# A change to a kernel

A Trainium2 kernel in Tile. Each change is traced through the code before it is run; then its result is given, and at the end why.

## The inputs

From the reference program:

~~~python
D_MODEL = 1024
BATCH = 1
SEQ = 1024
DEPTH = 1
CTX_LEN = 256
GRID_W = 64
RET_HEADS = 4
RET_DK = 128
RET_DV = 128
RET_QK = RET_HEADS * RET_DK
RET_V = RET_HEADS * RET_DV
DIFF_HEADS = 4
DIFF_HD = 64
DIFF_DV = 2 * DIFF_HD
DIFF_QK = DIFF_HEADS * 2 * DIFF_HD
DIFF_V = DIFF_HEADS * DIFF_DV
MIX_WIDTH = RET_V + DIFF_V
IN_COLS = 2 * RET_QK + 2 * RET_V + 2 * DIFF_QK + DIFF_V
D_FF = 2816
CONV_WIDTH = 3
CHUNK = 128
Q_BLOCK = 128
ROPE_BASE = 10000.0
EPS = 1e-6
GN_EPS = 1e-5
N_MOD = 6
kernel_name = "hybrid_retention_diffattn_dit_layer"
_drawn_inputs = setup_inputs
def setup_inputs(seed: int = 0) -> dict:
    key = jax.random.key(seed)
    ks = jax.random.split(key, 20)
    f32 = jnp.float32
    D = D_MODEL
    a = 5.0 + jnp.arange(RET_HEADS, dtype=f32)
    base_logit = jnp.log(2.0 ** a - 1.0)
    return {
        "x": jax.random.normal(ks[0], (BATCH, SEQ, D), f32),
        "c": jax.random.normal(ks[1], (BATCH, D), f32),
        "ctx": jax.random.normal(ks[2], (BATCH, CTX_LEN, D), f32),
        "c_ctx": jax.random.normal(ks[3], (D,), f32),
        "w_mod": jax.random.normal(ks[4], (DEPTH, D, N_MOD * D), f32) * (0.5 * D ** -0.5),
        "b_mod": jax.random.normal(ks[5], (DEPTH, N_MOD * D), f32) * 0.02,
        "norm1_g": 1.0 + 0.02 * jax.random.normal(ks[6], (DEPTH, D), f32),
        "w_in": jax.random.normal(ks[7], (DEPTH, D, IN_COLS), f32) * D ** -0.5,
        "ret_decay_logit": base_logit[None, None, :] + 0.1 * jax.random.normal(ks[8], (DEPTH, 2, RET_HEADS), f32),
        "ret_gn_g": 1.0 + 0.02 * jax.random.normal(ks[9], (DEPTH, 2, RET_V), f32),
        "diff_lambda": 0.1 * jax.random.normal(ks[10], (DEPTH, 4, DIFF_HD), f32),
        "diff_subln_g": 1.0 + 0.02 * jax.random.normal(ks[11], (DEPTH, DIFF_V), f32),
        "w_out": jax.random.normal(ks[12], (DEPTH, MIX_WIDTH, D), f32) * MIX_WIDTH ** -0.5,
        "norm2_g": 1.0 + 0.02 * jax.random.normal(ks[13], (DEPTH, D), f32),
        "w_up": jax.random.normal(ks[14], (DEPTH, D, 2 * D_FF), f32) * D ** -0.5,
        "conv_w": jax.random.normal(ks[15], (DEPTH, CONV_WIDTH, 2 * D_FF), f32) * CONV_WIDTH ** -0.5,
        "conv_b": 0.02 * jax.random.normal(ks[16], (DEPTH, 2 * D_FF), f32),
        "w_down": jax.random.normal(ks[17], (DEPTH, D_FF, D), f32) * D_FF ** -0.5,
        "final_g": 1.0 + 0.02 * jax.random.normal(ks[18], (D,), f32),
    }
def setup_inputs(seed=0):
    import zlib
    import numpy as np
    out = dict(_drawn_inputs(seed))
    spreads = {}
    factors = {'norm1_g': 6.214,
     'ret_gn_g': 8.0,
     'diff_lambda': 5.072,
     'diff_subln_g': 8.0,
     'norm2_g': 8.0,
     'conv_b': 8.0,
     'final_g': 2.903}
    for name, (base, spread) in spreads.items():
        noise = np.random.default_rng([zlib.crc32(name.encode()), seed]).standard_normal(out[name].shape)
        drawn = base * np.exp(spread * noise) if base else spread * noise
        out[name] = __import__('jax').numpy.asarray(drawn.astype(out[name].dtype))
    for name, factor in factors.items():
        out[name] = (out[name] * factor).astype(out[name].dtype)
    return out
~~~

## The kernel

This version passes the check below. Parts that the changes do not touch are left out, as marked.

~~~python
import itertools
from contextlib import ExitStack, nullcontext
import concourse.bass as bass
import concourse.tile as tile
from concourse import mybir
from concourse._compat import with_exitstack
F32 = mybir.dt.float32
F32R = mybir.dt.float32r
BF16 = mybir.dt.bfloat16
AF = mybir.ActivationFunctionType
ALU = mybir.AluOpType
AX = mybir.AxisListType
PSUM = bass.MemoryType.PSUM
DRAM = bass.MemoryType.DRAM
P = 128
D = 1024
KD = D // P
L = 1024
NT = L // P
# ... lines 20 to 23 left out
H = 4
# ... lines 25 to 42 left out
K_Q = K_REL + 2 * H * P
K_M = K_Q + 2 * H * P
K_K = K_M + 2 * P
NCONST = K_K + 2 * H
# ... lines 47 to 54 left out
OPS = dict(S="scores", M="least", E="exp", R="ratio", C="combine", T="turn", K="turned", V="values", O="out", Q="square", f="rstd", n="norm", Y="final", h="high", l="low")
# ... lines 56 to 58 left out
def r32(ap):
    return ap.bitcast(F32)
# ... lines 61 to 77 left out
):
    nc = tc.nc
    mm = nc.tensor.matmul
    kp = ctx.enter_context(tc.tile_pool(name="kp", bufs=1))
    edge = ctx.enter_context(tc.tile_pool(name="edge", bufs=1, side="right"))
    dr = ctx.enter_context(tc.tile_pool(name="dr", bufs=1, space=DRAM))
# ... lines 84 to 90 left out
    mhalf = kp.tile([P, 32], F32, name="mhalf")
    nc.vector.memset(mhalf, -0.5)
    ones = kp.tile([P, P], F32, name="ones")
    nc.vector.memset(ones, 1.0)
    def rsqrt(out_ap, in_ap, mul, eps, n):
        nc.vector.tensor_scalar(out=out_ap, in0=in_ap, scalar1=mul, scalar2=eps, op0=ALU.mult, op1=ALU.add)
        nc.gpsimd.tensor_tensor(out=out_ap, in0=out_ap, in1=mhalf[:, :n], op=ALU.pow)
    def order_only(ins, before):
        tc.add_manual_dep(ins, before.name, mybir.DependencyInfo(mybir.DependencyClass.NoSync, mybir.DependencyReason.DATA), reason="order")
    def in_order(start, engines=FORCE):
        last = {}
        for ins in nc.cur_bb.bb.instructions[start:]:
            if ins.engine not in engines:
                continue
            if ins.engine in last:
                order_only(ins, last[ins.engine])
            last[ins.engine] = ins
    def passes(ps, lt, rt, first, last, more=False):
        lh, ll = lt
        rh, rl = rt
# ... lines 111 to 113 left out
    rk_d = [dr.tile([P, L], F32, name=f"rk{h}") for h in range(H)]
    kvg_d = [dr.tile([P, H, 3, 2, P], F32, name=f"kvg{g}") for g in range(NKT // 2)]
    mod_d = [dr.tile([8, P, P], F32, name=f"mod{i}") for i in range(4)]
    part_d = [dr.tile([16, 32, 32], F32, name=f"part{i}") for i in range(4)]
    row_d = [dr.tile([32, 32], F32, name=f"row{i}") for i in range(4)]
    dq_d = [dr.tile([64, 2, 2, L], F32, name=f"dq{h}") for h in range(H)]
    dk_d = [dr.tile([64, 2, 2, LK], F32, name=f"dk{h}") for h in range(H)]
    dv_d = dr.tile([LK, 512], F32, name="dvd")
    x1_d = [dr.tile([P, D], F32, name=f"x1d{t}") for t in range(NT)]
# ... lines 123 to 131 stand in the diff
    nlam = kp.tile([P, 1], F32, name="nlam")
    subg = kp.tile([P, 2, H], F32, name="subg")
    aload = ctx.enter_context(ExitStack())
    with ExitStack() as p1:
        pctx = p1.enter_context(ExitStack())
        first = ExitStack()
        xr = first.enter_context(tc.tile_pool(name="xr", bufs=1, side="right"))
        hp = p1.enter_context(tc.tile_pool(name="hp", bufs=1))
        psx = p1.enter_context(ExitStack())
        pst = psx.enter_context(tc.tile_pool(name="pst1", bufs=3, space=PSUM, side="right"))
# ... lines 142 to 145 left out
        banks = dict(mm=itertools.cycle([ps_b] * 3 + [ps_a] * 2))
# ... lines 147 to 150 left out
        ev = p1.enter_context(tc.tile_pool(name="ev", bufs=2))
        wp = p1.enter_context(tc.tile_pool(name="wp", bufs=5))
        hT = [[hp.tile([P, KD, 512], F32R, name=f"hT{a}{i}") for i in range(2)] for a in range(2)]
        xs0 = [xr.tile([P, D], F32, name=f"xs{t}") for t in range(4)]
# ... lines 155 to 159 left out
        def split_slice(src, pool, spare=False):
            raw = ev.tile([P, 2, 512], F32, name="raw", tag="xhl") if spare else wr.tile([P, 2, 512], F32, name="raw")
            newest_raw[:] = newest_raw[-1:] + [nc.sync.dma_start(out=raw, in_=src)]
            if spare:
                order_only(newest_raw[1].ins, newest_raw[0].ins)
            whi = pool.tile([P, 2, 512], F32R, name="whi")
            wlo = pool.tile([P, 2, 512], F32R, name="wlo")
            high_parts.append(nc.scalar.copy(whi, raw))
            low_parts.append(nc.vector.tensor_tensor(out=wlo, in0=raw, in1=r32(whi), op=ALU.subtract))
            return whi, wlo
        last_low = []
        def stream_parts(b):
            sl = []
            def more():
                kk = len(sl)
                sl.append(split_slice(w_in[b][:, 2 * kk : 2 * kk + 2, :], m2p if (b, kk) in ((5, 1), (2, 3)) else wp, (b, kk) == (4, 3)))
                if (b, kk) == (1, 3):
                    last_low.append(low_parts[-1])
            def get(k, c0, c1):
                return tuple(t[:, k % 2, c0:c1] for t in sl[k // 2])
            return get, more
        def stream_block(b):
            get, more = stream_parts(b)
            for _ in range(KD // 2):
                more()
            return get
        rp = p1.enter_context(tc.tile_pool(name="rp", bufs=1))
        late = p1.enter_context(ExitStack())
        wr = late.enter_context(tc.tile_pool(name="wr", bufs=2))
# ... lines 189 to 197 left out
        def load_kv(h, g, nm, s0):
            kv = rt.tile([P, 2, 2, P], F32, name=nm, bufs=4)
# ... lines 200 to 203 left out
        def dv_row(c):
            return dv_d[c * P : (c + 1) * P, :].rearrange("p (h e) -> p h e", h=H)
        class Pair:
            def __init__(self, n):
                self.h, self.g = divmod(n, NT // 2)
                self.k = rt.tile([P, 2, P], F32, name="rk")
# ... lines 210 to 212 left out
            def score(self):
# ... lines 214 to 216 left out
                self.qq = rt.tile(over, F32, name="qq")
                nc.gpsimd.tensor_tensor(out=self.qq, in0=q.unsqueeze(2).to_broadcast(over), in1=qd[:, self.h].unsqueeze(1).to_broadcast(over), op=ALU.mult)
# ... lines 219 to 221 left out
                self.sc = rt.tile(over, F32, name="sc")
                nc.vector.tensor_tensor(out=self.sc, in0=pc.unsqueeze(2).to_broadcast(over), in1=dec[:, self.h].unsqueeze(1).to_broadcast(over), op=ALU.mult)
            def output(self, s):
                if s == 0:
                    self.po = tr_tile([P, 2, 2, P], "po")
                for d in range(2):
                    mm(self.po[:, s, d, :], self.sc[:, s, d, :], self.v[:, s, :], start=True, stop=False)
                    mm(self.po[:, s, d, :], self.qq[:, s, d, :], states_at[self.h][d][:, 2 * self.g + s, :], start=False, stop=True)
            def squares(self):
                self.o = rt.tile([P, 2, 2, P], F32, name="o")
                nc.scalar.copy(self.o, self.po)
                jk = rt.tile([P, P], BF16, name="jk")
                self.ss = rt.tile([P, 4], F32, name="ss")
# ... lines 235 to 241 stand in the diff
                    nc.vector.scalar_tensor_tensor(out=o, in0=o, scalar=self.ss[:, i : i + 1], in1=gn[:, i % 2, self.h * P : (self.h + 1) * P], op0=ALU.mult, op1=ALU.mult)
                self.y = rt.tile([P, 2, P], F32, name="y")
                nc.gpsimd.tensor_tensor(out=self.y, in0=self.o[:, :, 0, :], in1=self.o[:, :, 1, :], op=ALU.add)
                last_y[:] = [nc.gpsimd.tensor_tensor(out=self.y, in0=self.y, in1=self.sg, op=ALU.mult)]
            def turn(self, behind=None):
                pt = tr_tile([P, 2, P], "pyt")
                for s in range(2):
                    ins = nc.tensor.transpose(pt[:, s, :], self.y[:, s, :], ident)
# ... lines 250 to 264 stand in the diff
            one = [(0, 0, (0, 1)), (1, 0, (1, 0))]
            for g in range(1, 5):
                one += [(0, g, (0, 1) if g < 4 else (0,)), (1, 5 - g, (1, 0) if g < 4 else (1,))]
            seq = [(h, *step) for h in heads for step in one]
            kvs = []
            def load_until(n):
                for i in range(len(kvs), min(n, len(seq))):
                    h, d, g, _ = seq[i]
                    kvs.append(kvs[-1] if g == 0 and d == 1 else load_kv(h, g, "kvs", 0))
            def scaled_keys(i):
                h, d = seq[i][:2]
                ks = rt.tile([P, 2, P], F32, name="ks")
                keyed.append(nc.scalar.activation(ks, kvs[i][:, 0], AF.Copy, scale=kd[:, h, d : d + 1]))
                return ks
            load_until(4)
            yield
            ahead = scaled_keys(0)
            for i, (h, d, g, cs) in enumerate(seq):
                if i % len(one) == 0:
                    states_at[h] = [rt.tile([P, NT, P], F32, name=f"S{e}") for e in range(2)]
# ... lines 285 to 289 left out
                pu = tr_tile([P, 2, P], "pu")
                for c in cs:
                    mm(pu[:, c, :], ks[:, c, :], kv[:, 1, c, :], start=True, stop=True)
                for c in cs:
                    made[d] += 1
                    k = made[d] if made[d] >= 0 else NT - 1
                    dst = states_at[h][d][:, NT - 1 - k if d else k, :]
                    if last[d] is None:
                        nc.vector.tensor_copy(dst, pu[:, c, :])
                    else:
# ... lines 300 to 310 stand in the diff
            pairs, more = {}, states((2, 3))
            for n in range(-2, n_pairs + 3):
                if n + 2 < n_pairs:
                    pairs[n + 2] = Pair(n + 2)
                if n == -2:
                    continue
                if n + 1 < n_pairs:
                    pairs[n + 1].score()
                forming = per_head <= n < 3 * per_head
                if n == per_head - 1 or forming and n % 2 == 0:
                    next(more)
                yield
                if 0 <= n < n_pairs:
                    pairs[n].output(0)
                yield
                if forming:
                    next(more)
                yield
                if n == n_pairs + 2:
                    for _ in range(4):
                        yield
                    pairs[n - 3].turn(newest[0])
                elif n >= 3:
                    pairs[n - 3].turn()
# ... lines 335 to 341 stand in the diff
                    weight_sum(last_y[0])
                if forming:
                    next(more)
                yield
                yield
        side = {"g": iter(()), "rate": 0.0, "due": 0.0}
        def tick():
            side["due"] += side["rate"]
            while side["due"] >= 1.0:
                side["due"] -= 1.0
# ... lines 352 to 357 left out
        def natural(wget, lhs, tiles, finish):
            for t in tiles:
                pt = mm_tile("pn")
                for k in range(KD):
                    ins = passes(pt, lhs(t, k), wget(k, 0, 512), k == 0, k == KD - 1)
                    tick()
                stops.append(ins)
                finish(t, pt)
        def store_to(dst, func=AF.Copy, scale=1.0, c0=0, center=False):
            def fin(t, pt):
                st = ev.tile([P, 4, P], F32, name="st")
                nc.scalar.activation(st.rearrange("p h e -> p (h e)"), pt, func, scale=scale)
                if center:
# ... lines 371 to 373 left out
                    nc.vector.tensor_tensor(out=st, in0=st, in1=mu.unsqueeze(2).to_broadcast([P, 4, P]), op=ALU.subtract)
                nc.sync.dma_start(out=dst(c0 + t), in_=st)
            return fin
        def split_store(src, dst, eng=nc.vector):
            n = src.shape[-1]
            hl = ev.tile([P, 2, 512], F32R, name="xhl")
            nc.scalar.copy(hl[:, 0, :n], src)
            eng.tensor_tensor(out=hl[:, 1, :n], in0=src, in1=r32(hl[:, 0, :n]), op=ALU.subtract)
            nc.sync.dma_start(out=dst.rearrange("p m a l -> (p m) a l"), in_=r32(hl[:, :, :n]))
        def rotated(pt, dst, rtab, blk, scale, col0, h, hf, eng=nc.vector):
            if dst is None and hf == 0:
# ... lines 385 to 387 left out
            if dst is None:
                turned_q[h, hf] = xa
            xb = ev.tile([P, 512], F32, name="xb")
            halves = [nc.scalar.activation(xb[q : q + 64, :], pt[64 - q : P - q, :], AF.Copy, scale=scale) for q in (0, 64)]
            cs, sn = rtab[hf][:, 0, :], rtab[hf][:, 1, :]
            newest_read[:] = [nc.vector.scalar_tensor_tensor(out=xa, in0=pt, scalar=scale, in1=cs, op0=ALU.mult, op1=ALU.mult)]
            turned_by = eng.tensor_tensor(out=xb, in0=xb, in1=sn, op=ALU.mult)
            if eng is nc.gpsimd:
                first_turned.append(turned_by)
            both = nc.vector.tensor_tensor(out=xa, in0=xa, in1=xb, op=ALU.add)
            rotations.append((halves, newest_read[0], both))
# ... lines 399 to 401 left out
            elif dst is not None:
                nc.sync.dma_start(out=dst[h][:, c0 : c0 + 512], in_=xa)
            return xa
        def natural_copy(xa, h, hf):
# ... lines 406 to 409 left out
            key_copies.append(nc.scalar.copy(st, pk))
            for i in range(2):
                nc.sync.dma_start(out=kvg_d[1 + 2 * hf + i][:, h, 0], in_=st[:, 2 * i : 2 * i + 2, :])
        def transposed(wget, dst, rtab, blk, scale, col0, order, nat=False, eng=nc.vector):
            todo = None
            for h, hf in order:
                pt = mm_tile("pl")
                for k in range(KD):
                    newest[:] = [passes(pt, wget(k, h * P, (h + 1) * P), tuple(hT[a][hf][:, k, :] for a in range(2)), k == 0, k == KD - 1)]
# ... lines 419 to 421 left out
                xa = rotated(pt, dst, rtab, blk, scale, col0, h, hf, eng)
# ... lines 423 to 425 left out
        def modulations2():
            def load(n):
                wt = m2p.tile([P, D], F32, name="wm2", bufs=4)
# ... lines 429 to 432 left out
            for n in range(4 * KD + 3):
                if n < 4 * KD:
                    wts.append(load(n))
                i, k = divmod(n - 3, KD)
                if k == 0 and n >= 3:
                    done, acc = acc, m2p.tile([P, D], F32, name="macc", bufs=2)
                    nc.gpsimd.memset(acc, 0.0)
                    tc.keep_in_program_order(nc.sync.dma_start(out=acc[0:1, :], in_=rows[:, R_BMOD + (2 + i) * D : R_BMOD + (3 + i) * D]))
                if n >= 3:
                    added = nc.vector.scalar_tensor_tensor(out=acc, in0=wts.pop(0), scalar=csil[:, k, 0:1], in1=acc, op0=ALU.mult, op1=ALU.add)
                    if i == 3 and k > 3:
                        late_adds.append(added)
                if k == 3 and i > 0:
                    nc.gpsimd.dma_start(out=mod_d[i - 1].rearrange("r (q b) c -> (r q) (b c)", b=KD), in_=done)
                yield
            yield
            yield
            last_mod.append(nc.gpsimd.dma_start(out=mod_d[3].rearrange("r (q b) c -> (r q) (b c)", b=KD), in_=acc))
        last_mod = []
        def column_sums(i):
            t1 = ev.tile([P, 2, 512], F32, name="t1", tag="xhl").rearrange("p a b -> p (a b)")
            load = nc.gpsimd.dma_start(out=t1.rearrange("p (r c) -> p r c", c=P), in_=mod_d[i].rearrange("r p c -> p r c"))
            order_only(load.ins, last_mod[0].ins)
# ... lines 456 to 465 left out
        by_head = [(h, hf) for h in range(H) for hf in range(2)]
        m2c = p1.enter_context(ExitStack())
        with ExitStack() as p0:
            xp = p0.enter_context(tc.tile_pool(name="xp", bufs=1))
# ... lines 470 to 481 left out
            def mod_row(d):
                rws[d] = xp.tile([P, 2 * P], F32, name="rw", bufs=2)
                nc.scalar.copy(rws[d], mods[:, d % 2])
# ... lines 485 to 491 left out
            def square(xt, col):
                sq = xp.tile([P, D], BF16, name="sq", bufs=1)
                nc.scalar.activation(sq, xt, AF.Square, accum_out=sm[:, col : col + 1])
            def power(col):
                rsqrt(sm[:, col : col + 1], sm[:, col : col + 1], 1.0 / D, EPS, 1)
            def scale(xt, col, c0=0, c1=D):
                nc.vector.tensor_scalar(out=xt[:, c0:c1], in0=xt[:, c0:c1], scalar1=sm[:, col : col + 1], scalar2=None, op0=ALU.mult)
            def modulate(tiles, d, who, hi, lo, late=False):
                n = len(tiles) * P
                pt = pst.tile([P, 512], F32, name="pt", tag="tr")
                for i, t in enumerate(tiles):
                    nc.tensor.transpose(pt[:, i * P : (i + 1) * P], t[:, d * P : (d + 1) * P], ident)
                sh = mcol[:, d, 0, who : who + 1]
                a = mcol[:, d, 1, who : who + 1]
                nc.scalar.activation(hi, pt[:, :n], AF.Identity, scale=a, bias=sh)
                tmp = xp.tile([P, 512], F32, name="tmp", bufs=2)
                if late and d == 4:
                    nc.scalar.activation(tmp[:, :n], pt[:, :n], AF.Identity, scale=a, bias=sh)
                else:
                    nc.vector.tensor_scalar(out=tmp[:, :n], in0=pt[:, :n], scalar1=a, scalar2=sh, op0=ALU.mult, op1=ALU.add)
                eng = nc.gpsimd if d % 2 and d > 1 and (d, late) != (KD - 1, True) else nc.vector
                eng.tensor_tensor(out=lo, in0=tmp[:, :n], in1=r32(hi), op=ALU.subtract)
            mods, wts, rws = mm_tile("pr").rearrange("p (a b) -> p a b", a=2), {}, {}
            part = [mm_tile("pn") for _ in range(4)]
            sl, raws, xc = [], [], []
            xs1 = [xp.tile([P, D], F32, name=f"xs1_{t}") for t in range(4)]
            def wget(k, c0, c1):
                return tuple(t[:, k % 2, c0:c1] for t in sl[k // 2])
            def w_load(kk, i0=0, i1=2, eng=nc.sync):
                if i0 == 0:
                    raws.append(wr.tile([P, 2, 512], F32, name="raw"))
                eng.dma_start(out=raws[-1][:, i0:i1], in_=w_in[6][:, 2 * kk + i0 : 2 * kk + i1, :])
            def w_split(i0=0, i1=2, only=None):
                if i0 == 0 and only is not nc.vector:
                    sl.append(tuple(wp.tile([P, 2, 512], F32R, name=nm) for nm in ("whi", "wlo")))
                hi, lo = (t[:, i0:i1] for t in sl[-1])
                raw = raws[len(sl) - 1][:, i0:i1]
                if only is not nc.vector:
                    nc.scalar.copy(hi, raw)
                if only is not nc.scalar:
# ... lines 532 to 601 left out
            for k in range(KD):
# ... lines 603 to 659 left out
                if k == 5:
# ... lines 661 to 663 left out
                    for t in range(NTC):
                        xc.append(xp.tile([P, D], F32, name="xc", tag="wt", bufs=5))
# ... lines 666 to 688 left out
            for t in (4, 5):
                pt = mm_tile("pn")
# ... lines 691 to 710 left out
        for ins, before in zip(w_copies, (-4, -3, -2, -1)):
# ... lines 712 to 715 left out
        for h in range(H):
            pt = mm_tile("pc")
# ... lines 718 to 721 left out
        with tc.tile_pool(name="rc0", bufs=1) as r0:
# ... lines 723 to 772 left out
        for added in late_adds:
# ... lines 774 to 779 left out
        rt = rtx.enter_context(tc.tile_pool(name="rt", bufs=2, side="right", reuse_waits="tile"))
# ... lines 781 to 784 left out
        order_only(rotations[-2][1].ins, low_parts[slice0].ins)
# ... lines 786 to 790 left out
        banks.update(mm=itertools.cycle([ps_a, ps_a, mm2]), tr=itertools.cycle([pst] * 3 + [tr2] * 2))
        copied_at = []
        def copied_states():
            copied_at.append(len(nc.cur_bb.bb.instructions))
            natural_copy(*last_rk)
            copied_at[:] = [nc.cur_bb.bb.instructions[copied_at[0]]]
            yield from states((0, 1))
# ... lines 798 to 800 left out
        order_only(copied_at[0], stops[first_stop].ins)
        for made_key in keyed[:2]:
            order_only(made_key.ins, rk_turned.ins)
# ... lines 804 to 813 left out
        banks["mm"] = itertools.repeat(ps_a)
# ... lines 815 to 817 left out
        n_units = NT * H
        units = {}
        class Unit:
            def __init__(self, i):
# ... lines 822 to 825 left out
                self.pa, self.p, self.pt, self.aT = {}, {}, {}, None
# ... lines 827 to 843 left out
            def turn(self, g):
                self.pt[g] = psa.tile([P, 4, P], F32, name="pt", tag="s", bufs=2)
                for i in range(min(4, NKT - 4 * g)):
                    nc.tensor.transpose(self.pt[g][:, i, :], self.p[0][:, (4 * g + i) * P : (4 * g + i + 1) * P], ident)
            def turned(self, g):
                if self.aT is None:
                    self.aT = at.tile([P, NKT, P], F32, name="aT")
                n = min(4, NKT - 4 * g)
                nc.scalar.copy(self.aT[:, 4 * g : 4 * g + n, :], self.pt[g][:, :n, :])
# ... lines 853 to 857 left out
            def out(self):
                self.o = at.tile([P, P], F32, name="oa")
                nc.scalar.copy(self.o, self.pv)
            def square(self):
                self.ss = at.tile([P, 1], F32, name="ssa")
                jk = at.tile([P, P], BF16, name="jka")
                nc.scalar.activation(jk, self.o, AF.Square, accum_out=self.ss)
                self.e = at.tile([P, 1], F32, name="e")
                nc.gpsimd.tensor_tensor(out=self.e, in0=self.s[:, 0:1], in1=self.s[:, 0:1], op=ALU.mult)
            def rstd(self):
                nc.vector.scalar_tensor_tensor(out=self.ss, in0=self.e, scalar=EPS * P, in1=self.ss, op0=ALU.mult, op1=ALU.add)
                self.pool_ins = nc.gpsimd.tensor_tensor(out=self.ss, in0=self.ss, in1=mhalf[:, :1], op=ALU.pow)
            def norm(self):
                nc.scalar.activation(self.o, self.o, AF.Copy, scale=self.ss)
            def final(self):
                self.hi, self.lo = (yT[a][self.qt // 4][:, H + self.h, self.qt % 4 * P : (self.qt % 4 + 1) * P] for a in range(2))
# ... lines 874 to 877 left out
            def low(self):
                nc.vector.scalar_tensor_tensor(out=self.lo, in0=self.py, scalar=self.gain, in1=r32(self.hi), op0=ALU.mult, op1=ALU.subtract)
# ... lines 880 to 883 left out
        def load(i):
# ... lines 885 to 894 left out
            if i == 0:
                parts = []
                for m in (1, 0):
                    parts += [q_part(a, m, m + 1, 0, 2 * P) for a in range(2)]
                    parts += [k_part(a, m, m + 1) for a in range(2)]
                parts += [q_part(a, 0, 2, 2 * P, 4 * P) for a in range(2)]
                for before, part in zip(parts, parts[1:]):
                    order_only(part.ins, before.ins)
# ... lines 903 to 917 left out
        for i in range(3):
            with tc.issue_after(last_y[0].ins):
                fore.append(load(i))
        def early():
            for u in range(3):
                units[u] = Unit(u)
                vars(units[u]).update(fore[u])
            for n in range(max(AHEAD) + 1):
                for op in AHEAD.get(n, "").split():
                    u = int(op[0]) if op[0].isdigit() else 0
                    at = len(nc.cur_bb.bb.instructions)
                    units[u].run(op[1:] if u else op)
                    made[op] = nc.cur_bb.bb.instructions[at]
                yield
# ... lines 932 to 936 left out
        order_only(made["1C"], newest_read[0].ins)
        order_only(made["R"], made["M0"])
        order_only(made["C"], made["1M0"])
        halves, read, both = rotations[-2]
        for half in halves:
            order_only(half.ins, made["E1"])
        order_only(read.ins, made["M0"])
        order_only(both.ins, made["1M1"])
        with tc.issue_after(first_turned[0].ins):
            load_values(0)
        order_only(first_turned[1].ins, last_va[0].ins)
        for had in fore + [vars(units[u]) for u in range(3)]:
# ... lines 949 to 951 left out
    ypa = ctx_ya.enter_context(tc.tile_pool(name="ypa", bufs=1))
    ctx_y = ctx.enter_context(ExitStack())
    ypb = ctx_y.enter_context(tc.tile_pool(name="ypb", bufs=1))
    yT = [[p.tile([P, KD, 512], F32R, name=f"yT{a}{i}") for i, p in enumerate((ypa, ypb))] for a in range(2)]
    ctx_wo = ctx.enter_context(ExitStack())
    wo = ctx_wo.enter_context(tc.tile_pool(name="wo", bufs=1, reuse_waits="tile"))
    g1 = wo.tile([P, D], F32, name="g1")
    def out_weights(srcs, sl, eng=nc.sync, low=nc.vector, lag=0, after=()):
        raws = []
        srcs = [src[:, k, :] for src in srcs for k in range(4)]
        for k in range(len(srcs) + lag):
            if k < len(srcs):
                raw = wo.tile([P, 512], F32, name="woraw", bufs=5)
                wo_loads.append(eng.dma_start(out=raw, in_=srcs[k]))
                raws.append(raw)
            yield
            if k >= lag:
                whi = wo.tile([P, 512], F32R, name="wohi", bufs=8)
                wlo = wo.tile([P, 512], F32R, name="wolo", bufs=8)
                wo_casts.append(nc.scalar.copy(whi, raws[k - lag]))
                part = low.tensor_tensor(out=wlo, in0=raws[k - lag], in1=r32(whi), op=ALU.subtract)
                for ins in after:
                    order_only(part.ins, ins.ins)
# ... lines 975 to 987 stand in the diff
        turns = {}
        start = len(nc.cur_bb.bb.instructions)
        order = sorted(TAU.items(), key=lambda it: it[1] % 1.0)
        for n in range(n_units + 8):
            if 2 < n < n_units:
                units[n] = Unit(n)
                vars(units[n]).update(fore[n])
# ... lines 995 to 1012 stand in the diff
                u = n - int(t)
                if 0 <= u < n_units and (u > 1 or op not in EARLY) and (op, u) not in MOVED:
                    turns[op, u] = len(nc.cur_bb.bb.instructions)
                    units[u].run(op)
                    turns[op, u] = nc.cur_bb.bb.instructions[turns[op, u]]
                for o, v in MOVED.get((op, u), ()):
                    units[v].run(o)
                if op == "f" and n >= 12:
                    with tc.issue_after(units[min(n - 6, n_units - 1)].pool_ins.ins):
                        next(wo_gen, None)
            if n + 3 < n_units:
                after = units[n - 5].pool_ins if n >= 5 else last_va[0]
                with tc.issue_after(after.ins):
                    fore.append(load(n + 3))
# ... lines 1027 to 1034 left out
    def split_op(src, after=None):
        hi = wop.tile([P, 4, P], F32R, name="whi")
        lo = wop.tile([P, 4, P], F32R, name="wlo")
        cast = nc.scalar.copy(hi, src)
        highs.append(cast)
        if after is not None:
            order_only(cast.ins, after.ins)
        lows.append(nc.vector.tensor_tensor(out=lo, in0=src, in1=r32(hi), op=ALU.subtract))
        return hi, lo
    def raw_load(name, src, o=None):
        o = wst.tile([P, KD, P], F32, name=name) if o is None else o
        nc.sync.dma_start(out=o, in_=src)
        return o
    steps = []
    def product(ps, op, tt, first):
        hi, lo = op
        for k in range(4):
            steps.append(passes(ps, (hi[:, k, :], lo[:, k, :]), (tt[0][:, k, :], tt[1][:, k, :]), first and k == 0, k == 3, not first))
            tick()
    B11, B21, B22, T1 = [tuple(yT[a][i][:, c : c + 4, :] for a in range(2)) for i, c in ((0, 0), (0, 4), (1, 0), (1, 4))]
    keptp = ctx.enter_context(ExitStack())
    x1k = keptp.enter_context(tc.tile_pool(name="x1k", bufs=1, side="right", reuse_waits="tile"))
# ... lines 1057 to 1062 left out
    x1 = [(x1lp if t < 4 else x1hp).tile([P, D], F32, name=f"x1_{t}") for t in range(NT - 1)]
    x1.append(x1k.tile([P, D], F32, name="x1_7"))
# ... lines 1065 to 1067 left out
    for t in range(NT):
        x1_loads.append(nc.sync.dma_start(out=x1[t], in_=x[t * P : (t + 1) * P, :]))
    def norm2(t):
        sq = xo.tile([P, D], BF16, name="sq2")
        nc.scalar.activation(sq, x1[t], AF.Square, accum_out=sm2[:, t : t + 1])
        rsqrt(sm2[:, t : t + 1], sm2[:, t : t + 1], 1.0 / D, EPS, 1)
# ... lines 1074 to 1078 left out
    def turned(hf, d, raw, on_act):
        pt = pst.tile([P, 512], F32, name="pt3", tag="bank")
        for i in range(4):
            last_turn[hf, d] = nc.tensor.transpose(pt[:, i * P : (i + 1) * P], x1[4 * hf + i][:, d * P : (d + 1) * P], ident)
        if on_act:
            nc.scalar.activation(raw, pt, AF.Identity, scale=m2[:, 1, d : d + 1], bias=m2[:, 0, d : d + 1])
        else:
            nc.vector.tensor_scalar(out=raw, in0=pt, scalar1=m2[:, 1, d : d + 1], scalar2=m2[:, 0, d : d + 1], op0=ALU.mult, op1=ALU.add)
    def split_to(src, tt, c):
        nc.scalar.copy(tt[0][:, c, :], src)
        nc.vector.tensor_tensor(out=tt[1][:, c, :], in0=src, in1=r32(tt[0][:, c, :]), op=ALU.subtract)
    def turned0():
        for d in range(KD):
            turned(0, d, raw0[:, d, :], d % 2 == 0)
            split_to(raw0[:, d, :], (B11, B21)[d // 4], d % 4)
            yield
# ... lines 1095 to 1098 left out
    def plain(o, src):
        nc.sync.dma_start(out=o, in_=src)
    def added(o, src):
        nc.gpsimd.dma_start(out=o, in_=src, accum_op=ALU.add)
    def up_sums(j):
# ... lines 1104 to 1108 left out
        added(s2, b1)
        added(s2, b2)
        added(s1, b2)
        added(s3, b1)
# ... lines 1113 to 1116 left out
    def up_rest(j, ops):
# ... lines 1118 to 1124 left out
        added(b[:, 0:4, :], ops["p6"])
# ... lines 1126 to 1128 left out
            ops.update(p1=a[:, 0:4, :], p2=a[:, 4:8, :])
    def sums_in_place(a, b):
        a1, a2, b1, b2 = a[:, 0:4, :], a[:, 4:8, :], b[:, 0:4, :], b[:, 4:8, :]
        nc.gpsimd.tensor_tensor(out=b1, in0=b1, in1=b2, op=ALU.add)
        nc.gpsimd.tensor_tensor(out=a1, in0=b1, in1=a1, op=ALU.add)
        nc.gpsimd.tensor_tensor(out=a2, in0=a2, in1=a1, op=ALU.add)
    plus_one = nc.vector.tensor_scalar(out=m2[:, 1, :], in0=m2[:, 1, :], scalar1=1.0, scalar2=None, op0=ALU.add)
    for i in range(3):
        gate_cols = cl[:, COL_CW + i * 44 + NF : COL_CW + (i + 1) * 44]
        nc.vector.tensor_scalar(out=gate_cols, in0=gate_cols, scalar1=-1.0, scalar2=None, op0=ALU.mult)
# ... lines 1139 to 1145 stand in the diff
    def out_step(cc, a, sl, first, last, by_tile=False):
        order = [(k, t) for t in range(4) for k in range(4)] if by_tile else [(k, t) for k in range(4) for t in range(4)]
        for k, t in order:
            ins = passes(cc[t], tuple(g[:, k, t * P : (t + 1) * P] for g in a), sl[k], first and k == 0, last and k == 3, not first)
            groups.append(ins)
            if len(groups) in (1, 8):
                order_only(turns[("T1", n_units - 2) if len(groups) == 1 else ("Y", n_units - 1)], ins.ins)
            tick()
            if by_tile and k == 3:
                yield t
    def run(g):
        for _ in g:
            pass
    def weights(src, *after):
# ... lines 1160 to 1173 stand in the diff
            part = nc.vector.scalar_tensor_tensor(out=tt[1][:, k, :], in0=raw[:, k, :], scalar=sign, in1=r32(tt[0][:, k, :]), op0=ALU.mult, op1=ALU.subtract)
            for ins in after:
                order_only(part.ins, ins.ins)
            parts.append(part)
        return parts
    def gate(dst, src, part, op, eng=nc.vector):
        gated = wo.tile([P, 512], F32, name="gated", bufs=2)
        nc.vector.tensor_tensor(out=gated, in0=src, in1=g1[:, part], op=ALU.mult)
        return eng.tensor_tensor(out=dst[:, part], in0=dst[:, part], in1=gated, op=op)
    def done(t, part):
        nc.sync.dma_start(out=x1_d[t][:, part], in_=x1[t][:, part])
    run(wo_gen)
    c1 = [(psB if t < 2 else psC).tile([P, 512], F32, name=f"o1_{t}", tag="bank") for t in range(4)]
    c2 = [psA.tile([P, 512], F32, name=f"o2_{t}", tag="bank") for t in range(4)]
    run(out_step(c1, Y12, wo_first[:4], True, True, True))
    sum_operand(t1_d, Y11, 0)
    w3 = weights(ws_d[3])
# ... lines 1191 to 1197 stand in the diff
    for t in range(4):
# ... lines 1199 to 1214 stand in the diff
    run(out_step(c1, Y12, w6, False, True))
    for t in range(4):
# ... lines 1217 to 1223 stand in the diff
    for t in out_step(c1, Y11, w7, False, True, True):
        gate(rows0[t], c1[t], right, ALU.subtract)
        done(t, right)
        norm2(t)
    w2 = weights(A12)
    beside(turned0(), 0.36, -3.0)
    for t in out_step(c1, Y12, w4, False, True, True):
        gate(rows1[t], c1[t], right, ALU.subtract, nc.gpsimd)
        done(4 + t, right)
    c1 = [(psB if t < 2 else psC).tile([P, 512], F32, name=f"o3_{t}", tag="bank") for t in range(4)]
    for t in out_step(c1, Y22, w2, True, True, True):
        gate(rows1[t], c1[t], left, ALU.subtract)
        done(4 + t, left)
# ... lines 1237 to 1247 left out
    def turned1():
        def less(o, a, b):
            nc.vector.tensor_tensor(out=o, in0=a, in1=b, op=ALU.subtract)
        def negated_less(o, a, b):
            nc.vector.scalar_tensor_tensor(out=o, in0=a, scalar=-1.0, in1=b, op0=ALU.mult, op1=ALU.subtract)
        for c in range(4):
# ... lines 1254 to 1257 left out
            yield
# ... lines 1259 to 1265 left out
            yield
        for c in range(4):
# ... lines 1268 to 1271 left out
            yield
    def bank(name, pool=None):
        return (next(bank_cycle) if pool is None else pool).tile([P, 512], F32, name=name, tag="bank")
    def first_sum(chain, second, after=None):
        ua = cmb.tile([P, L], F32, name="ua", bufs=2)
        copy = nc.scalar.copy(ua[:, :512], chain)
        if after is not None:
            order_only(copy.ins, after.ins)
        nc.vector.tensor_tensor(out=ua[:, :512], in0=second, in1=ua[:, :512], op=ALU.add)
        return ua
    def in_place(j):
        a, b = raws[j]
        return dict(p3=a[:, 4:8, :], p4=b[:, 4:8, :], p5=b[:, 0:4, :], p6=a[:, 0:4, :], p7=b[:, 0:4, :])
    chain, second, first, fifth, third = {}, {}, {}, {}, {}
# ... lines 1286 to 1288 left out
    for j in range(NPRE):
        chain[j] = bank("chain", psA)
        product(chain[j], early[j][0], B11, True)
        second[j] = bank("second", psB)
        product(second[j], early[j][1], B21, True)
        if j == 0:
            order_only(last_turn[1, 0].ins, steps[-2].ins)
            order_only(last_turn[1, 4].ins, steps[-1].ins)
        if j < 2:
            split_ahead += [split_op(ops[i][("p5", "p3")[j]]) for i in range(NSUM)]
            if j == 0:
                for i in range(NSUM):
                    plain(ops[i]["p7"], w_up[i][:, 0:4, :])
                    added(ops[i]["p7"], w_up[i + NF][:, 0:4, :])
            first[j] = first_sum(chain[j], second[j])
    ops.append(up_sums(NSUM))
# ... lines 1305 to 1314 left out
    bank_cycle = itertools.cycle([psC] * 2 + [psB] * 2 + [psA] * 4)
    with ExitStack() as p4:
        up = p4.enter_context(tc.tile_pool(name="up", bufs=2, side="right", reuse_waits="tile"))
        def conv(u, idx, after=None):
# ... lines 1319 to 1321 left out
            if after is not None:
                order_only(ins.ins, after.ins)
# ... lines 1324 to 1327 left out
        def down_operands(j, g):
# ... lines 1329 to 1332 left out
            if not odd:
                s34 = up.tile([P, 2, 512], F32, name="s34", bufs=1)
                nc.vector.tensor_tensor(out=s34[:, 0, :], in0=lo, in1=hi, op=ALU.subtract)
# ... lines 1336 to 1340 left out
            nc.vector.tensor_tensor(out=s21[:, 0, :], in0=s21[:, 1, :], in1=held["lo"], op=ALU.subtract)
            eng.dma_start(out=a_d[1][m], in_=s21)
            nc.vector.tensor_tensor(out=held["s34"][:, 1, :], in0=lo, in1=s21[:, 0, :], op=ALU.subtract)
            eng.dma_start(out=a_d[2][m], in_=held["s34"])
        class Block:
# ... lines 1346 to 1352 left out
            def begin(self):
                j = self.j
                if j < NPRE:
                    self.chain = chain[j]
                else:
                    self.chain, second[j] = bank("chain"), bank("second")
                    product(self.chain, self.op("p1"), B11, True)
                    product(second[j], self.op("p2"), B21, True)
                self.ua = first[j] if j in first else first_sum(self.chain, second[j], last.copied if j == NSUM else None)
                self.ub = up.tile([P, L], F32, name="ub")
            def middle(self):
                j = self.j
                product(self.chain, self.op("p6"), T2, False)
                if j == 1:
                    order_only(last.ended[2].ins, steps[-1].ins)
                self.copied = nc.scalar.copy(self.ua[:, 512:], self.chain)
# ... lines 1369 to 1374 left out
                product(self.chain, self.op("p7"), T3, False)
                copied.append(nc.scalar.copy(self.ub[:, 512:], self.chain))
                nc.vector.tensor_tensor(out=self.ub[:, 512:], in0=self.fifth, in1=self.ub[:, 512:], op=ALU.add)
            def end(self):
                if self.j >= NSUM:
                    product(self.third, self.op("p3"), B22, False)
                product(self.chain, self.op("p4"), T4, False)
                self.ended = steps[-4:]
                nc.vector.tensor_tensor(out=self.ua[:, 512:], in0=self.third, in1=self.ua[:, 512:], op=ALU.add)
                nc.scalar.copy(self.ub[:, :512], self.chain)
            def gated(self, after=None):
                ta = conv(self.ua, self.j, copied[1] if self.j == 1 else None)
                tb = conv(self.ub, self.j + NF, after if self.j == 0 else None)
                silu = nc.scalar.activation(ta, ta, AF.Silu)
                silus[self.j] = silu
                if after is not None:
                    order_only(silu.ins, after.ins)
# ... lines 1392 to 1394 left out
        for j in range(NF):
            late_gate = 0 < j < 4
            if NSUM < j + 1 < NF:
                ops.append(up_sums(j + 1))
            blk = Block(j)
            blk.begin()
            if last is not None:
# ... lines 1402 to 1409 left out
        for ins in (silus[0], turned_on[NF]):
            order_only(ins.ins, high_of[NSUM, "p6"].ins)
        order_only(taps[1].ins, low_of[NPRE, "p2"].ins)
        order_only(mults[1].ins, low_of[NSUM, "p4"].ins)
        C = 512
# ... lines 1415 to 1437 left out
    with ExitStack() as p5:
# ... lines 1439 to 1442 left out
        def a_pair(i, m, n=2, alone=False):
            if n == 1:
                raw = resident(F32)
                nc.sync.dma_start(out=raw, in_=a_d[i][m][:, 0, :])
            else:
                raw = flat(raw_load(next(slots), a_d[i][m].rearrange("p c (a b) -> p (c a) b", b=P)))
# ... lines 1449 to 1497 left out
        def gated_row(t, cols, src, xt, tmp=None):
# ... lines 1499 to 1603 left out
        for n in range(2):
            part = slice(n * C // 2, (n + 1) * C // 2)
# ... lines 1606 to 1643 left out
def lay_out(inputs):
# ... lines 1645 to 1660 left out
    pairs = w_in[4:6].reshape(2, P, KD, H, 2, 64).swapaxes(4, 5)
# ... lines 1662 to 1688 left out
~~~

## The check

Each version is built for the chip and then run in the instruction-level simulator with its race detector on. The run must end, and the outputs must be finite and agree with the reference within bounds. A version can fail by a data race, a semaphore race, a deadlock, NaN or inf, wrong values, a read of memory that it has not written, or a refusal by the build. The simulator fills memory that was never written with NaN and refuses most reads of bytes that still belong to an earlier tile. Tile gives a tile its slot at its first write; tiles of one tag take their slots in the order in which the code first writes them, while other ready work may be reordered; a deadlock over slots is found when the kernel is built. The race detector takes semaphore waits and drains, with what follows from them, as order. Queue order serves between TensorE's matmuls and transposes, except in the row-tile case below; on another engine it does not order a compute instruction's write after an earlier compute instruction's read, whatever the distance. It also counts as data races, when nothing orders them, two engines on one PSUM bank and 32-partition quadrant, reads included; two matmuls from different row tiles of one tiling mode into one bank and quadrant; and two Pool instructions in which different Q7 cores both read or both write the same 16 partitions, the cores being counted from each operand's start partition. A wait on an engine's compute instruction covers its earlier compute instructions. Most reads of SBUF or PSUM bytes last written under another tensor's name are refused, padding included.

## Change 1, to the kernel above

~~~diff
--- before.py
+++ after.py
@@ -123,9 +123,9 @@
     M = NF // 2
     a_d = [[dr.tile([P, 2, 512], F32, name=f"ad{i}_{m}") for m in range(M)] for i in range(3)]
     a_d.append([dr.tile([P, 2, 512], F32, name=f"ad3_{m}") for m in range((M + 1) // 2)])
-    yr_d = dr.tile([P, 2, H, 512], F32, name="yrd")
+    yr_d = dr.tile([P, H, 512], F32, name="yrd")
     sg_d = [dr.tile([P, H, 512], F32, name=f"sgd{i}") for i in range(4)]
-    v12_d, b22_d, t1_d, t4_d = sg_d
+    t1_d, t2_d, t3_d, t4_d = sg_d
     ws_d = [dr.tile([P, 4, 512], F32, name=f"wsd{i}") for i in range(4)]
     A11, A12, A21, A22 = [w_out[i][:, c : c + 4, :] for i in range(2) for c in (0, 4)]
     m2 = kp.tile([P, 2, KD], F32, name="m2")
@@ -235,7 +235,7 @@
                 for i in range(4):
                     nc.scalar.activation(jk, self.o[:, i // 2, i % 2, :], AF.Square, accum_out=self.ss[:, i : i + 1])
                 nc.scalar.activation(self.ss, self.ss, AF.Identity, bias=geps)
-                self.power = nc.gpsimd.tensor_tensor(out=self.ss, in0=self.ss, in1=mhalf[:, :4], op=ALU.pow)
+                nc.gpsimd.tensor_tensor(out=self.ss, in0=self.ss, in1=mhalf[:, :4], op=ALU.pow)
             def gate(self):
                 for i in range(4):
                     o = self.o[:, i // 2, i % 2, :]
@@ -250,15 +250,13 @@
                     if behind is not None:
                         order_only(ins.ins, behind.ins)
                 left = H * NT // 2 - 1 - (self.h * NT // 2 + self.g)
-                yr = rt.tile([P, 2, 2, P], F32R, name="yr", bufs=1) if left > 1 else rt.tile([P, 2, 2, P], F32R, name="yr", tag=("qq", "sc")[left])
-                o = self.g % 2 * 2 * P
-                if self.g // 2 == 0:
-                    nc.scalar.mul(r32(yr[:, 0]), pt, -1.0)
-                    nc.sync.dma_start(out=v12_d[:, self.h, o : o + 2 * P].rearrange("p (s l) -> p s l", s=2), in_=r32(yr[:, 0]))
-                    return
-                nc.scalar.copy(yr[:, 0], pt)
-                nc.vector.tensor_tensor(out=yr[:, 1], in0=pt, in1=r32(yr[:, 0]), op=ALU.subtract)
-                nc.sync.dma_start(out=yr_d[:, :, self.h, o : o + 2 * P].rearrange("p a (s l) -> p a s l", s=2), in_=r32(yr))
+                yr = rt.tile([P, 2, P], F32, name="yr") if left > 1 else rt.tile([P, 2, 2, P], F32, name="yr", tag=("qq", "sc")[left])[:, 0]
+                second, o = self.g // 2, self.g % 2 * 2 * P
+                nc.scalar.mul(yr, pt, 1.0 if second else -1.0)
+                for to in (yr_d,) if second else (t3_d, t1_d):
+                    nc.sync.dma_start(out=to[:, self.h, o : o + 2 * P].rearrange("p (s l) -> p s l", s=2), in_=yr)
+                if second:
+                    nc.gpsimd.dma_start(out=t1_d[:, self.h, o : o + 2 * P].rearrange("p (s l) -> p s l", s=2), in_=yr, accum_op=ALU.add)
         keyed, key_copies = [], []
         states_at, last_y, turned_q, newest, first_turned, newest_read, rotations, made = {}, [], {}, [], [], [], [], {}
         def states(heads):
@@ -300,11 +298,11 @@
                         nc.vector.scalar_tensor_tensor(out=dst, in0=last[d], scalar=cd[:, d * H + h : d * H + h + 1], in1=pu[:, c, :], op0=ALU.mult, op1=ALU.add)
                     last[d] = dst
                 yield
-        w_terms = [(i, a, k) for i, a in ((0, A22), (2, A21), (1, ws_d[0]), (3, ws_d[1])) for k in range(4)]
+        w_terms = [(i, a, k) for i, a in ((0, A22), (2, A21), (1, ws_d[0]), (3, ws_d[1])) for k in (0, 2)]
         def weight_sum(after):
             if w_terms:
                 i, a, k = w_terms.pop(0)
-                added = nc.gpsimd.dma_start(out=ws_d[i][:, k, :], in_=a[:, k, :], accum_op=ALU.add)
+                added = nc.gpsimd.dma_start(out=ws_d[i][:, k : k + 2, :], in_=a[:, k : k + 2, :], accum_op=ALU.add)
                 order_only(added.ins, after.ins)
         def outputs():
             n_pairs, per_head = H * NT // 2, NT // 2
@@ -335,7 +333,6 @@
                 if 0 <= n < n_pairs:
                     pairs[n].output(1)
                     pairs[n].squares()
-                    weight_sum(pairs[n].power)
                 yield
                 if 0 <= n - 1 < n_pairs:
                     pairs[n - 1].gate()
@@ -975,13 +972,22 @@
                 sl.append((whi, wlo))
     wo_first, wo_casts, wo_loads = [], [], []
     wo_gen = out_weights((A11, ws_d[0]), wo_first, nc.gpsimd, nc.gpsimd, 2)
+    def first_tokens():
+        raws = []
+        for h in range(H + 2):
+            if h < H:
+                raws.append(wo.tile([P, 512], F32, name="woraw", bufs=5))
+                nc.gpsimd.dma_start(out=raws[h], in_=yr_d[:, h, :])
+            yield
+            if h > 1:
+                nc.scalar.copy(yT[0][1][:, h - 2, :], raws[h - 2])
+                nc.gpsimd.tensor_tensor(out=yT[1][1][:, h - 2, :], in0=raws[h - 2], in1=r32(yT[0][1][:, h - 2, :]), op=ALU.subtract)
+    wo_gen = itertools.chain(first_tokens(), wo_gen)
     def joined_tokens(h, half):
         raw = wo.tile([P, 512], F32, name="woraw", bufs=5)
         nc.gpsimd.tensor_tensor(out=raw, in0=r32(yT[0][half][:, H + h, :]), in1=r32(yT[1][half][:, H + h, :]), op=ALU.add)
-        if half:
-            nc.gpsimd.dma_start(out=t4_d[:, h, :], in_=raw, accum_op=ALU.add)
-        else:
-            nc.sync.dma_start(out=b22_d[:, h, :], in_=raw)
+        for to in (t4_d,) if half else (t2_d, t3_d):
+            nc.gpsimd.dma_start(out=to[:, h, :], in_=raw, accum_op=ALU.add)
     with ExitStack() as p2:
         at = p2.enter_context(tc.tile_pool(name="at", bufs=2, reuse_waits="tile"))
         psa = p2.enter_context(tc.tile_pool(name="psa", bufs=1, space=PSUM, reuse_waits="tile"))
@@ -995,18 +1001,11 @@
             if n == 9:
                 with tc.issue_after(units[n - 5].pool_ins.ins):
                     nc.gpsimd.dma_start(out=g1, in_=row_d[0].rearrange("p c -> (p c)").partition_broadcast(P))
-            if n in (8, 10):
-                with tc.issue_after(units[n - 5].pool_ins.ins):
-                    nc.gpsimd.dma_start(out=yT[n // 2 - 4][1][:, 0:H, :], in_=yr_d[:, n // 2 - 4])
             if n == 4:
-                nc.sync.dma_start(out=t1_d[:, :, :], in_=yr_d[:, 0])
-            if n == 20:
-                nc.sync.dma_start(out=t4_d[:, :, :], in_=t1_d[:, :, :])
-            for src in {8: (yr_d[:, 1],), 14: (v12_d,)}.get(n, ()):
-                with tc.issue_after(units[n - 5].pool_ins.ins):
-                    for h in (0, 2):
-                        nc.gpsimd.dma_start(out=t1_d[:, h : h + 2, :], in_=src[:, h : h + 2, :], accum_op=ALU.add)
-            for half, when in ((0, (10, 17, 25, 33)), (1, (23, 28, 32))):
+                nc.sync.dma_start(out=t2_d[:, :, :], in_=t1_d[:, :, :])
+            if n in (17, 23, 30):
+                nc.sync.dma_start(out=t4_d[:, n // 6 - 2, :], in_=t2_d[:, n // 6 - 2, :])
+            for half, when in ((0, (12, 18, 25, 33)), (1, (21, 28, 34))):
                 if n in when:
                     joined_tokens(when.index(n), half)
             for op, t in order:
@@ -1139,7 +1138,6 @@
     order_only(plus_one.ins, turns["M0", n_units - 8])
     nc.vector.tensor_tensor(out=m2[:, 1, :], in0=m2[:, 1, :], in1=cl[:, COL_N2 : COL_N2 + KD], op=ALU.mult)
     rows0, rows1 = x1[:4], x1[4:]
-    v_added = []
     left, right = slice(0, 512), slice(512, D)
     (Y11, Y21), (Y12, Y22) = (B11, B21), (B22, T1)
     groups = []
@@ -1160,14 +1158,14 @@
         sl = []
         run(out_weights((src,), sl, after=after))
         return sl
-    def sum_operand(src, tt, half, plus=None, turn=False, after=()):
+    def sum_operand(src, tt, half, turn=False, after=()):
         raw = raw0[:, 4 * half : 4 * half + 4, :]
-        nc.sync.dma_start(out=raw, in_=src[:, :, :])
-        if plus is not None:
-            for h in (0, 2):
-                added = nc.gpsimd.dma_start(out=raw[:, h : h + 2, :], in_=plus[:, h : h + 2, :], accum_op=ALU.add)
-                order_only(added.ins, units[n_units - 1].pool_ins.ins)
-                v_added.append(added)
+        n = H if src is not t4_d else H - 1
+        nc.sync.dma_start(out=raw[:, :n, :], in_=src[:, :n, :])
+        if n < H:
+            nc.sync.dma_start(out=raw[:, 3, :], in_=t2_d[:, 3, :])
+            for a in range(2):
+                nc.gpsimd.tensor_tensor(out=raw[:, 3, :], in0=raw[:, 3, :], in1=r32(yT[a][1][:, D // P - 1, :]), op=ALU.add)
         sign, parts = -1.0 if turn else 1.0, []
         for k in range(H):
             cast = nc.scalar.mul(tt[0][:, k, :], raw[:, k, :], sign)
@@ -1191,7 +1189,7 @@
     last_cast = wo_casts[-1]
     for t in range(4):
         order_only(x1_loads[t].ins, wo_loads[-1].ins)
-    sum_operand(t1_d, Y12, 1, b22_d, True, (last_cast,))
+    sum_operand(t2_d, Y12, 1, True, (last_cast,))
     run(out_step(c2, Y11, wo_first[4:], True, True))
     for t in range(4):
         gate(rows1[t], c1[t], left, ALU.add)
@@ -1199,16 +1197,13 @@
         freed = gate(rows0[t], c2[t], right, ALU.subtract)
     w6 = weights(ws_d[1], freed)
     run(out_step(c2, Y21, w3, False, True))
-    parts = sum_operand(v12_d, Y11, 0, b22_d, after=(wo_casts[-1], freed))
+    parts = sum_operand(t3_d, Y11, 0, after=(wo_casts[-1], freed))
     pre = [raw_load("wra" if j < 2 else "wrb", w_up[j]) for j in range(NPRE)]
     early = [[split_op(a[:, c : c + 4, :]) for c in (0, 4)] for a in pre]
     for part in lows[-2 * NPRE :]:
         order_only(part.ins, freed.ins)
     for part in parts:
         order_only(part.ins, lows[-1].ins)
-    for a in range(2):
-        part = nc.gpsimd.dma_start(out=t4_d[:, H - 1, :], in_=r32(yT[a][1][:, D // P - 1, :]), accum_op=ALU.add)
-        order_only(part.ins, v_added[-1].ins)
     w7 = weights(ws_d[2])
     for t in range(4):
         gate(rows0[t], c2[t], left, ALU.add)
@@ -1217,7 +1212,7 @@
         freed = gate(rows0[t], c1[t], left, ALU.add)
         done(t, left)
     w4 = weights(A22, freed)
-    sum_operand(t4_d, Y12, 1, b22_d, after=(freed,))
+    sum_operand(t4_d, Y12, 1, after=(freed,))
     raws = [up_load(j) for j in range(NSUM)]
     for a, b in raws:
         sums_in_place(a, b)
~~~

### Trace

**Step 1. Hunks in order.**
- Scratch: `yr_d` becomes `[P, H, 512]`. `sg_d` is renamed `t1_d, t2_d, t3_d, t4_d`.
- `squares`: the name `self.power` goes.
- `Pair.turn`: one fp32 `yr`, tags default/`qq`/`sc`; stores to `t3_d` and `t1_d`, or to `yr_d` plus an accumulate into `t1_d`.
- `w_terms`: 8 terms of two k each. The call `weight_sum(pairs[n].power)` goes.
- `first_tokens`: loads `yr_d` through `woraw` and splits into `yT[a][1][:, 0:4]`.
- `joined_tokens`: accumulates into `t4_d`, or into `t2_d` and `t3_d`.
- Unit loop: `t1_d` to `t2_d` at n = 4, one-head copies `t2_d` to `t4_d`, new join times.
- `v_added` goes.
- `sum_operand`: `plus` goes, and there is a special path for `t4_d`.
- Its callers, and the removed tail accumulates into `t4_d`.

**Step 2. The algebra.** The names give Y11 = first tokens of retention, Y21 = first tokens of attention, Y12 and Y22 the later tokens. Formerly `t1_d` = Y12 - Y11. The second operand was -(t1 + Y21), the third Y21 - Y11, and the fourth t4 + Y21 = Y12 - Y11 + Y22 + Y21.

Now `t1_d` starts as -Y11 and gains Y12. `t2_d` = t1 + Y21, `t3_d` = -Y11 + Y21, and `t4_d` must be t2 + Y22. The plan agrees with the old sums, provided every head of each array is seeded.

**Step 3. `Pair.turn`.** Pairs with `g` = 0, 1 have `second` = 0 and store at o = 0 and 256 of head h, with sign -1. Pairs with `g` = 2, 3 have `second` = 1 and hit the same columns o = 0 and 256.

Is the accumulate base written? For each h, g = 0, 1 are turned before g = 2, 3, since `pairs[n - 3].turn()` goes by rising n. The last pair, n = 15, is turned at `n == n_pairs + 2` through the same expression. So `t1_d` and `t3_d` are complete for all four heads. The shapes `[P, 2, P]` match on both sides.

The accumulate is issued by `nc.gpsimd`, as the Trainium skill's DMA page requires for accumulation. Same-byte ordering is a completion wait that Tile generates from the overlap on `t1_d`.

**Step 4. `yr` space and tags.** The old default tag held one 2 KiB tile. The new one holds two of 1 KiB. For `left` 1 and 0 the tile is `[P, 2, 2, P]` fp32 under `sc` and `qq`, with slice `[:, 0]` used. Growth is zero. The low-part subtraction out of PSUM is gone, so only ScalarE reads `pt` here.

**Step 5. `w_terms`.** There are 4 operands × k in (0, 2) = 8 terms, each covering k and k + 1, so all 16 rows remain covered. The surviving call is `weight_sum(last_y[0])`. The slices have unchanged coverage if at least 8 calls happen. Nothing printed reads `self.power` any more.

**Step 6. `first_tokens`.** h = 0: load 0. h = 1: load 1. h = 2: load 2, then split 0. h = 3: load 3, then split 1. h = 4, 5: splits 2 and 3.

At most three or four `woraw` slots of five are live, and `joined_tokens` adds a short-lived one whose reader is issued directly after its writer. No wait circle shows. `run(wo_gen)` exhausts the chain before the first `out_step(c1, Y12, ...)`, so Y12 is fully written. GpSimd reads and writes SBUF only. `raws` are the bytes that the DMA from `yr_d` wrote.

**Step 7. `t2_d` and `t3_d`.** At n = 4 the whole `t1_d` goes to `t2_d`, after all retention pairs in program order. Half 0 joins run at n = 12, 18, 25, 33 for h = 0, 1, 2, 3. The old times 10, 17, 25, 33 are no later, so the attention rows they read are traced already. Each accumulate lands on a seeded head in both arrays. `t2_d` and `t3_d` close.

**Step 8. `t4_d`, the seeds run by hand.** The line is:

`if n in (17, 23, 30): nc.sync.dma_start(out=t4_d[:, n // 6 - 2, :], in_=t2_d[:, n // 6 - 2, :])`
- n = 17: 17 // 6 = 2, index 0.
- n = 23: 23 // 6 = 3, index 1.
- n = 30: 30 // 6 = 5, index 3.

Index 2 would need n from 24 to 29. No such n is in the tuple, so `t4_d[:, 2, :]` is never seeded.

Does another line write it? The whole-array copy `t4_d[:, :, :]` from `t1_d` at n = 20 is removed. `Pair.turn` touches only `yr_d`, `t3_d` and `t1_d`. The remaining writer is `joined_tokens(h, 1)`.

**Step 9. The consumer.** Half 1 joins run at n = 21, 28, 34 for h = 0, 1, 2. At n = 21 head 0 was seeded at 17. At n = 28 head 1 was seeded at 23. At n = 34, `out=t4_d[:, 2, :], in_=raw, accum_op=ALU.add` reads its destination. The loop runs to `n_units + 8` = 40, so n = 34 is reached.

The Trainium skill's DMA page says that an accumulate reads its destination and writes it later. Those bytes are unwritten in this kernel, and the simulator holds NaN there. NaN + Y22 is NaN, so the head stays NaN on all 128 × 512 elements.

**Step 10. Does the NaN get used?** `sum_operand(t4_d, Y12, 1, after=(freed,))` has n = H - 1 = 3 and loads `raw[:, :3, :]` from `t4_d[:, :3, :]`, head 2 included. `nc.scalar.mul(tt[0][:, 2, :], raw[:, 2, :], 1.0)` gives NaN. `out_step(c1, Y12, w4, ...)` then multiplies it into all rows of `c1`, which `gate` subtracts from `rows1`.

The seed for head 3 at n = 30 is useless: `raw[:, 3, :]` comes from `t2_d[:, 3, :]` plus both `yT` parts, and `t4_d[:, 3, :]` is never read.

**Step 11. Other places.** In `sum_operand` the head 3 path adds `yT[a][1][:, 7, :]` on GpSimd from SBUF, which is legal, and `t2_d[:, 3]` was joined at n = 33. The Y12 slot is overwritten in k 0 to 3 only, so row 7 (in Y22) is intact.

The calls on `t2_d` with `turn=True` and on `t3_d` for Y11 match the old operands. `v_added` has no printed reader left.

**Step 12. Weighing.** One fault is certain on every schedule: head 2 of `t4_d` is accumulated onto unwritten DRAM. No earlier race or slot circle was found. The read itself meets never-written memory, so a refusal as such a read is the near alternative. Since the unwritten bytes here are NaN-filled, the forecast is that the failure shows as NaN, either on the accumulate or where ScalarE takes `raw`.

Verdict before the run: it produces NaN or inf (chance of passing: 3 in 100).

### Result

The version produced NaN or inf.

~~~text
NonfiniteError: sgd3_155 has 65536 nan elements, 33.33333333333333%
~~~

## Trying a fix

Steps 8 and 9 found it. In `sgd3_155`, which is `t4_d`, the 65536 NaN elements are one head of 128 × 512, a third of the three heads that `sum_operand` loads. The third seed must name head 2, after its half 0 join at n = 25 and before n = 34.

~~~diff
--- before.py
+++ after.py
@@ -1004,5 +1004,5 @@
             if n == 4:
                 nc.sync.dma_start(out=t2_d[:, :, :], in_=t1_d[:, :, :])
-            if n in (17, 23, 30):
+            if n in (17, 23, 29):
                 nc.sync.dma_start(out=t4_d[:, n // 6 - 2, :], in_=t2_d[:, n // 6 - 2, :])
             for half, when in ((0, (12, 18, 25, 33)), (1, (21, 28, 34))):
~~~

29 // 6 - 2 is 2, so heads 0, 1 and 2 are seeded at 17, 23 and 29, each after its join into `t2_d` at 12, 18 and 25 and before its join into `t4_d` at 21, 28 and 34. Head 3 keeps its own path. The patch adds no tile or transfer. The remaining risk is a race or a slot circle that the NaN hid; it looks small. Chance of passing: 85 in 100.

The patched version passed the check.

The run confirms that a seed of head 2 at n = 29 cures the fault in the simulator; the patched version was not run on a chip. Nothing of the change is given up: the seed of head 3 that it replaces had no reader. With the printed index only n from 26 to 29 serves: `n // 6 - 2` is 2 from 24 to 29, and at 24 and 25 the seed would be copied before the join of n = 25 into `t2_d`.

## Why change 1 failed

The Trainium skill's DMA page gives the ground: an accumulating DMA reads its destination, so something must have written those bytes first. Before the change the whole copy `t4_d[:, :, :]` from `t1_d` at n = 20 seeded all four heads ahead of every accumulate into `t4_d`, so no index had to be right. The per-head copies protect only the heads that `n // 6 - 2` names.

On a chip (not run) head 2 would hold whatever the DRAM held plus Y22, without the `t2_d` term, so the product would be wrong.

The trace in hindsight. The cause was reached. Step 8 decided it by running `n // 6 - 2` for 17, 23 and 30; steps 9 and 10 carried the NaN to the load. Step 12 is false where it says the NaN shows "either on the accumulate or where ScalarE takes `raw`": the count fits the three-head load from `t4_d`, which lies between them. The result settles the doubt between a refusal as never-written memory and a NaN report. Step 5 rested on a number of calls of `weight_sum` that it did not count. Step 7's comparison with the old times is sound for the half 0 joins, but no step checked the first half 1 join, which moved from n = 23 to n = 21; whether its rows are ready by then rests on the timetable `TAU`, which is left out. The patched version keeps both of these parts, so it clears them for the simulator.

To carry over. When a whole-array copy is replaced by per-slice copies whose index is computed from the loop counter, evaluate the index for each listed trip and compare the set with the slices later accumulated into and read.
